# A change to a kernel

A Trainium2 kernel in raw Bass for eight cores. Each change is traced through the code before it is run; then its result is given, and at the end why.

## The inputs

From the reference program:

~~~python
D_MODEL = 1024
BATCH = 16
SEQ = 2048
DEPTH = 1
CHUNK = 64
Q_BLOCK = 128
N_MEM = 256
EPS = 1e-5
NEG_INF = -1e30
D_MIX = D_MODEL
MLA_HEADS = 8
MLA_NOPE = 64
MLA_ROPE = 32
MLA_V = 64
MLA_Q_RANK = 256
MLA_KV_RANK = 128
ROPE_THETA = 10000.0
SSD_HEADS = 8
SSD_HEADDIM = 64
SSD_INNER = SSD_HEADS * SSD_HEADDIM
SSD_GROUPS = 2
SSD_STATE = 128
SSD_CONV = 4
SSD_CONV_DIM = SSD_INNER + 2 * SSD_GROUPS * SSD_STATE
DT_MIN = 0.001
DT_MAX = 0.1
IN_COLS = MLA_Q_RANK + MLA_KV_RANK + MLA_ROPE + SSD_INNER + SSD_CONV_DIM + SSD_HEADS
XA_HEADS = 4
XA_HEAD_DIM = D_MODEL // XA_HEADS
N_EXPERT_GROUPS = 4
EXPERTS_PER_GROUP = 8
N_EXPERTS = N_EXPERT_GROUPS * EXPERTS_PER_GROUP
TOP_K = 2
D_EXPERT = 256
DEEPNORM_ALPHA = (2.0 * DEPTH) ** 0.25
DEEPNORM_BETA = (8.0 * DEPTH) ** -0.25
kernel_name = "hybrid_mla_ssd_hmoe_deepnorm"
def setup_inputs(seed: int = 0) -> dict:
    key = jax.random.key(seed)
    ks = jax.random.split(key, 40)
    L = DEPTH
    def nrm(k, shape, fan_in, scale=1.0):
        return jax.random.normal(k, shape, jnp.float32) * (scale * fan_in ** -0.5)
    def gain(k, n):
        return 1.0 + 0.02 * jax.random.normal(k, (L, n), jnp.float32)
    def small(k, shape):
        return 0.01 * jax.random.normal(k, shape, jnp.float32)
    dt0 = jnp.exp(jax.random.uniform(ks[9], (L, SSD_HEADS), jnp.float32,
                                     minval=math.log(DT_MIN), maxval=math.log(DT_MAX)))
    return {
        "x": jax.random.normal(ks[0], (BATCH, SEQ, D_MODEL), jnp.float32),
        "mem": jax.random.normal(ks[1], (BATCH, N_MEM, D_MODEL), jnp.float32),
        "w_in": nrm(ks[2], (L, D_MODEL, IN_COLS), D_MODEL),
        "mla_q_norm": gain(ks[3], MLA_Q_RANK),
        "w_q_up": nrm(ks[4], (L, MLA_Q_RANK, MLA_HEADS * (MLA_NOPE + MLA_ROPE)), MLA_Q_RANK),
        "mla_kv_norm": gain(ks[5], MLA_KV_RANK),
        "w_kv_up": nrm(ks[6], (L, MLA_KV_RANK, MLA_HEADS * (MLA_NOPE + MLA_V)), MLA_KV_RANK),
        "ssd_conv_w": nrm(ks[7], (L, SSD_CONV, SSD_CONV_DIM), SSD_CONV),
        "ssd_conv_b": small(ks[8], (L, SSD_CONV_DIM)),
        "ssd_dt_bias": dt0 + jnp.log(-jnp.expm1(-dt0)),
        "ssd_a_log": jnp.log(jax.random.uniform(ks[10], (L, SSD_HEADS), jnp.float32,
                                                minval=1.0, maxval=16.0)),
        "ssd_d": 1.0 + 0.1 * jax.random.normal(ks[11], (L, SSD_HEADS), jnp.float32),
        "ssd_norm": gain(ks[12], SSD_INNER),
        "w_out": nrm(ks[13], (L, D_MIX, D_MODEL), D_MIX, DEEPNORM_BETA),
        "ln1_g": gain(ks[14], D_MODEL),
        "ln1_b": small(ks[15], (L, D_MODEL)),
        "xa_wq": nrm(ks[16], (L, D_MODEL, D_MODEL), D_MODEL),
        "xa_wk": nrm(ks[17], (L, D_MODEL, D_MODEL), D_MODEL),
        "xa_wv": nrm(ks[18], (L, D_MODEL, D_MODEL), D_MODEL, DEEPNORM_BETA),
        "xa_wo": nrm(ks[19], (L, D_MODEL, D_MODEL), D_MODEL, DEEPNORM_BETA),
        "ln2_g": gain(ks[20], D_MODEL),
        "ln2_b": small(ks[21], (L, D_MODEL)),
        "router_group_w": nrm(ks[22], (L, D_MODEL, N_EXPERT_GROUPS), D_MODEL),
        "router_group_b": small(ks[23], (L, N_EXPERT_GROUPS)),
        "router_expert_w": nrm(ks[24], (L, D_MODEL, N_EXPERTS), D_MODEL),
        "router_expert_b": small(ks[25], (L, N_EXPERTS)),
        "expert_w_gate": nrm(ks[26], (L, N_EXPERTS, D_MODEL, D_EXPERT), D_MODEL),
        "expert_w_up": nrm(ks[27], (L, N_EXPERTS, D_MODEL, D_EXPERT), D_MODEL),
        "expert_w_down": nrm(ks[28], (L, N_EXPERTS, D_EXPERT, D_MODEL), D_EXPERT, DEEPNORM_BETA),
        "ln3_g": gain(ks[29], D_MODEL),
        "ln3_b": small(ks[30], (L, D_MODEL)),
    }
~~~

## The kernel

This version passes the check below. Parts that the changes do not touch are left out, as marked.

~~~python
import numpy as np
from contextlib import ExitStack
import concourse.bass as bass
import concourse.mybir as mybir
from concourse.bass_utils import run_bass_kernel_spmd
F32 = mybir.dt.float32
BF16 = mybir.dt.bfloat16
AF = mybir.ActivationFunctionType
ALU = mybir.AluOpType
N_CORES = 8
SEQ = 2048
D = 1024
NT = SEQ // 128
NG = SEQ // 512
ALPHA = 2.0 ** 0.25
# ... lines 16 to 25 stand in the diff
        self.eng = {"pe": nc.tensor, "act": nc.scalar, "dve": nc.vector, "pool": nc.gpsimd, "sp": nc.sync}
        self.sem = {k: es.enter_context(nc.semaphore("s_" + k)) for k in ("pe", "act", "dve", "pool")}
        self.cnt = {k: 0 for k in self.sem}
        self.dsem = [es.enter_context(nc.semaphore("d%d" % i)) for i in range(n_dma)]
        self.dcnt = [0] * n_dma
        n_cast = 16
        self.qslots = {"sp": list(range(0, (n_dma - n_cast) // 2)), "pool": list(range((n_dma - n_cast) // 2, n_dma - n_cast)),
                       "cast": list(range(n_dma - n_cast, n_dma))}
        self.qnext = {"sp": 0, "pool": 0, "cast": 0}
        self.seen = {}
        self.bregs = {}
    def _semof(self, key):
        return self.sem[key] if isinstance(key, str) else self.dsem[key]
    def _need(self, eng, reads, writes):
        need = {}
        def add(k, v):
# ... lines 42 to 48 stand in the diff
            if need.get(k, 0) < v:
                need[k] = v
# ... lines 51 to 56 stand in the diff
            for k, v in t.r.items():
                add(k, v)
        return need
    def _wait(self, eng, key, val):
        if self.seen.get((eng, key), 0) >= val:
            return
        self.eng[eng].wait_ge(self._semof(key), val)
        self.seen[(eng, key)] = val
    def _waits(self, eng, reads, writes):
        for k, v in self._need(eng, reads, writes).items():
            self._wait(eng, k, v)
# ... lines 68 to 75 left out
    def op(self, eng, reads, writes, emit):
        need = self._need(eng, reads, writes)
        keys = list(need)
        attach = keys[-1] if keys else None
        for k in keys[:-1]:
            self._wait(eng, k, need[k])
        r = emit()
        first, last = (r[0], r[-1]) if isinstance(r, list) else (r, r)
        if attach is not None:
            first._wait_ge(self._semof(attach), need[attach])
            self.seen[(eng, attach)] = need[attach]
        self.cnt[eng] += 1
        last.then_inc(self.sem[eng], 1)
        self._commit((eng, self.cnt[eng]), reads, writes)
    def dma(self, q, out, in_, reads=(), writes=(), out_off=None, in_off=None, bound=None, slots=None, cond=None):
        self._waits(q, reads, writes)
# ... lines 92 to 110 left out
    def barrier(self, engines=("pe", "act", "dve", "pool", "sp"), full=False):
        skip = () if full else set(self.qslots["cast"])
        for e in engines:
            for k in self.sem:
                if self.cnt[k] > 0:
                    self._wait(e, k, self.cnt[k])
# ... lines 117 to 119 left out
def v3(ap, b):
    return ap.rearrange("p (a b) -> p a b", b=b)
def build(n_seq=2, stop_after=None, dumps=()):
    nc = bass.Bass("TRN2", target_bir_lowering=False)
    def din(name, shape):
        return nc.dram_tensor(name, list(shape), F32, kind="ExternalInput").ap()
# ... lines 126 to 160 left out
    NTOK = n_seq * SEQ
    NTI = (2 * NTOK) // 128 + 31
# ... lines 163 to 171 left out
    YS = nc.dram_tensor("YS", [NTI * 128, D], BF16, kind="Internal").ap()
# ... lines 173 to 180 left out
    with es:
        S = Sched(nc, es)
        def sb(name, shape, dt):
            return es.enter_context(nc.sbuf_tensor(name, list(shape), dt))
        ident_bf = sb("ident_bf", [128, 128], BF16)
        ones_bf = sb("ones_bf", [128, 128], BF16)
        ones_f = sb("ones_f", [128, 128], F32)
        tri_f = sb("tri_f", [128, 128], F32)
# ... lines 189 to 200 left out
        dcol = sb("dcol_s", [128, 4], F32)
        ncol = sb("ncol_s", [128, 4], F32)
        rb = sb("rb_s", [128, 36], F32)
        rw = sb("rw_s", [128, 8 * 36], BF16)
        small = sb("small", [128, 512], F32)
# ... lines 206 to 222 left out
        tC = T()
        tLN = T()
        tSmall = T()
        A = sb("arenaA", [128, 16384], BF16)
        H = sb("arenaH", [128, 16384], F32)
        K = sb("arenaK", [128, 16384], BF16)
        W = sb("arenaW", [128, 24576], BF16)
        lnst = sb("lnst", [128, 64], F32)
# ... lines 231 to 237 stand in the diff
                self.ap = ap
                self.toks = toks
            @property
            def bf(self):
                return self.ap.bitcast(BF16)
        busy = set()
        def ps1(hold=False):
            b = pstate["b"]
            while b in busy:
                b = (b + 1) % 8
            pstate["b"] = (b + 1) % 8
            bk_ = Bank(PS[b // 2][:, (b % 2) * 512:(b % 2) * 512 + 512], [PT_[b]])
            bk_.idx = [b]
            if hold:
                busy.add(b)
            return bk_
        def ps2(hold=False):
# ... lines 255 to 265 left out
        def psrel(bk_):
            for b in bk_.idx:
                busy.discard(b)
        def Wf(lo, hi):
            return W[:, lo:hi].bitcast(F32)
# ... lines 271 to 274 left out
        def dump(name, ap, toks):
            if name in dump_d:
                S.dma("pool", out=dump_d[name], in_=ap, reads=toks)
# ... lines 278 to 305 left out
        def rstd_from(dst, src, scale, reads, writes, eps=EPS):
            S.op("act", reads, writes, lambda: nc.scalar.activation(out=dst, in_=src, func=AF.Ln, scale=scale, bias=eps))
            S.op("act", [], writes, lambda: nc.scalar.activation(out=dst, in_=dst, func=AF.Exp, scale=-0.5))
# ... lines 309 to 336 left out
        catT = v3(K[:, :], SEQ)
        hview = v3(H[:, :], D)
        tH2D = [T() for _ in range(GT)]
        for s in range(n_seq):
# ... lines 341 to 410 left out
            xsT = v3(Hb(4096, 8192), SEQ)
            BT = v3(Hb(8192, 10240), SEQ)
            CT = v3(Hb(10240, 12288), SEQ)
            cqT = v3(Hb(12288, 14336), SEQ)
            ckvT = Hb(14336, 15360)
            kpe = Hb(15360, 16384)
            tZ, tXs, tB, tCt, tCq, tCkv, tKpe = T(), T(), T(), T(), T(), T(), T()
# ... lines 418 to 426 left out
            for tg in range(NG):
                cols = slice(tg * 512, (tg + 1) * 512)
# ... lines 429 to 438 left out
                bk = ps1()
# ... lines 440 to 445 left out
                ba, bb = ps1(), ps1()
# ... lines 447 to 457 left out
            for c in range(8):
# ... lines 459 to 465 left out
                for tg in range(NG):
                    p_, a_ = pre[tg % 2], acc[tg % 2]
                    tp, ta = tPre[tg % 2], tAcc[tg % 2]
                    bx = ps1()
# ... lines 470 to 486 left out
            S.op("act", [tDt], [tDt], lambda: nc.scalar.activation(out=dt_tok[:], in_=dt_tok[:], func=AF.Ln, bias=1.0))
            if stop_after == "P2":
                dump("cqT", cqT[:, 0, :], [tCq])
                dump("ckvT", ckvT, [tCkv])
                dump("kpe", kpe, [tKpe])
                dump("zs", zs[:, 0, :], [tZ])
                dump("xsT", xsT[:, 0, :], [tXs])
                dump("BT", BT[:, 0, :], [tB])
                dump("dt", dt_tok[:], [tDt])
                break
            S.barrier(engines=("act", "dve", "pool", "sp"))
# ... lines 498 to 617 stand in the diff
                    homes = [(W, 20544, 24576), (W, 14592, 16448), (LNGB, 0, 2048), (LNBB, 0, 2048)]
                for nm_, sz in (("R", 2048), ("E", 1024), ("xdt", 512), ("B", 256), ("DEC", 1024), ("xdte", 512), ("c0", 256),
                                ("M0", 512), ("M1", 512), ("C0", 512), ("C1", 512), ("c1", 256)):
                    for n_, (t_, lo, hi) in enumerate(homes):
                        if hi - lo >= sz:
                            at[nm_] = t_[:, lo:lo + sz]
# ... lines 624 to 637 stand in the diff
            prev_f = Wf(9984, 11008)
            prev_bf = W[:, 11008:11520]
# ... lines 640 to 772 stand in the diff
            S.barrier(engines=("act", "dve", "pool", "sp"))
            wout = v3(W[:, 0:8192], 1024)
            tWoL = [T() for _ in range(8)]
            for k in range(8):
                S.dma("sp", out=wout[:, k, :], in_=DWB["wout"][k * 128:(k + 1) * 128, :], reads=[tDW["wout"][k]], writes=[tWoL[k]])
            load_ln(0)
            xres = [Wf(8192, 10240), Wf(10240, 12288)]
            hbW = [W[:, 12288:13312], W[:, 13312:14336]]
            tXr, tHb = [T(), T()], [T(), T()]
            tH = [T() for _ in range(NT)]
# ... lines 783 to 807 left out
            S.barrier(engines=("act", "dve", "pool", "sp"))
# ... lines 809 to 836 left out
            for c in range(8):
                b_ = ps1()
# ... lines 839 to 1018 left out
            S.barrier(engines=("act", "dve", "pool", "sp"))
        if stop_after is None:
# ... lines 1021 to 1103 left out
            def scoped(f):
                n0 = len(nc.m.functions[0].allocations)
                f()
                for a_ in nc.m.functions[0].allocations[n0:]:
                    if isinstance(a_, mybir.Register):
                        S.eng[ENG_OF[a_.engine]].free_register(bass.RegisterHandle(a_.name, a_.engine))
            ENG_OF = {mybir.EngineType.SP: "sp", mybir.EngineType.PE: "pe"}
            def moe_w(ti):
                S._waits("sp", [tTab], [])
                for r_, o_ in zip(r_sp, (0, 96, 192)):
                    nc.sync.reg_load(r_, tabI[0:1, o_ + ti:o_ + ti + 1])
                ev = nc.sync.snap(r_sp[0], min_val=0, max_val=(NEXP - 1) * 128)
                sv = nc.sync.snap(r_sp[1], min_val=0, max_val=(NB - 1) * 6144)
                cv = nc.sync.snap(r_sp[2], min_val=0, max_val=1)
                S.dma("sp", out=W[:, bass.ds(sv, 6144)], in_=WEB[bass.ds(ev, 128), :], writes=[tEw[ti % NB]], cond=cv)
# ... lines 1119 to 1122 left out
            def moe_x(ti):
                S.dma("pool", out=xg[ti % 4], in_=XB[:, :], in_off=xidx[:, ti:ti + 1], bound=NTOK - 1, reads=[tXi], writes=[tXg[ti % 4]])
# ... lines 1125 to 1136 left out
            def moe_TH(ti):
                i = ti % 2
                pb = ps1()
                S.op("pe", [tHd[i], tC], pb.toks, lambda: [nc.tensor.transpose(
                    pb.bf[:, k * 128:(k + 1) * 128], hdn[i][:, k * 128:(k + 1) * 128], ident_bf[:]) for k in range(2)])
                S.op("dve", pb.toks, [tHt_[i]], lambda: nc.vector.tensor_copy(out=hdT[i], in_=v3(pb.bf[:, 0:256], 128)))
            def moe_D(ti):
                i = ti % 2
                bd2 = ps2()
                S.op("pe", [tHt_[i], tEw[ti % NB]], bd2.toks, lambda: [nc.tensor.matmul(
                    bd2.ap[:, hf * 512:(hf + 1) * 512], hdT[i][:, fc, :], W[:, bass.ds(wslot[ti] + (4096 + fc * 1024 + hf * 512), 512)],
# ... lines 1148 to 1154 stand in the diff
            moe_reg(0)
            moe_TR(0)
            moe_TR(1)
            tmpP = v3(A[:, 0:GT * 128].bitcast(F32), 32)
            posf = A[:, GT * 128:GT * 128 + GT * 4].bitcast(F32)
            posI = mo_i[:, 0:GT * 2]
            pq = lambda f: S.op("dve", [tM, tRk, tP], [tP], f)
            npre = 8
            h2a = [A[:, i * 2048:(i + 1) * 2048].bitcast(F32) for i in range(npre)]
# ... lines 1164 to 1172 stand in the diff
                if ti + 2 < NTI:
                    moe_TR(ti + 2)
# ... lines 1175 to 1180 stand in the diff
                    pq(lambda: V_.reduce_sum(out=posf, in_=tmpP, axis=AXX_))
                    pq(lambda: V_.tensor_tensor(out=posI, in0=RK[:], in1=posf, op=ALU.subtract))
                    pq(lambda: V_.tensor_scalar_mul(out=G12[:], in0=G12[:], scalar1=1.0 / ALPHA))
                    for g in range(min(npre, (n_seq - 1) * NT)):
                        S.dma("sp", out=h2a[g], in_=H2D[g * 128:(g + 1) * 128, :], reads=[tP, tM, tH2D[g]], writes=[tH2[g], tP, tM])
            scoped(lambda: moe_D(NTI - 1))
            for g in range(npre, (n_seq - 1) * NT):
                S.dma("sp", out=h2w[g - npre], in_=H2D[g * 128:(g + 1) * 128, :], reads=[tH2D[g]], writes=[tH2[g]] + tEw)
            S.barrier(engines=("pool",))
            NYB = 8
# ... lines 1191 to 1200 left out
            def comb_prefetch(i):
                gt = order[i]
                for k in range(2):
                    S.dma("pool", out=ybuf[i % NYB][k], in_=YS[:, :], in_off=posI[:, gt * 2 + k:gt * 2 + k + 1], bound=NTI * 128 - 1,
                          reads=[tP], writes=[tYb[i % NYB][k]])
            def comb_gen(i):
                gt = order[i]
                hh, th = h2_of(gt), tH2[gt]
# ... lines 1209 to 1246 left out
        S.barrier(engines=("sp",), full=True)
# ... lines 1248 to 1280 left out
    dcol = np.stack([sd[pair * 2 + (np.arange(128) // 64)] for pair in range(4)], axis=1)
    ncol = g("ssd_norm").reshape(4, 128).T
# ... lines 1283 to 1316 left out
~~~

## The check

Each version is built for the chip and then run in the instruction-level simulator with its race detector on. The run must end, and the outputs must be finite and agree with the reference within bounds. A version can fail by a data race, a semaphore race, a deadlock, NaN or inf, wrong values, a read of memory that it has not written, or a refusal by the build. The simulator fills memory that was never written with NaN and refuses most reads of bytes that still belong to an earlier tile.

## Change 1, to the kernel above

~~~diff
--- before.py
+++ after.py
@@ -16,10 +16,11 @@
 EPS = 1e-5
 NEXP = 32
 class T:
-    __slots__ = ("w", "r")
-    def __init__(self):
+    __slots__ = ("w", "r", "p")
+    def __init__(self, p=False):
         self.w = None
         self.r = {}
+        self.p = p
 class Sched:
     def __init__(self, nc, es, n_dma=80):
         self.nc = nc
@@ -42,7 +43,7 @@
             if k == eng:
                 if eng == "pe":
                     return
-                if self.cnt[eng] - v >= 4:
+                if self.cnt[eng] - v >= 16:
                     return
             if self.seen.get((eng, k), 0) >= v:
                 return
@@ -51,6 +52,10 @@
         for t in reads:
             if t.w is not None:
                 add(*t.w)
+            if t.p:
+                for k, v in t.r.items():
+                    if k != eng:
+                        add(k, v)
         for t in writes:
             if t.w is not None:
                 add(*t.w)
@@ -231,7 +236,7 @@
         tLNS = [T() for _ in range(4)]
         lnstate = {"i": 0}
         PS = [es.enter_context(nc.psum_tensor("ps%d" % i, [128, 1024], F32)) for i in range(4)]
-        PT_ = [T() for _ in range(8)]
+        PT_ = [T(True) for _ in range(8)]
         pstate = {"b": 0}
         class Bank:
             def __init__(self, ap, toks):
@@ -498,120 +503,108 @@
             qT = [A[:, i * 2048:(i + 1) * 2048] for i in range(2)]
             kT = [A[:, (2 + i) * 2048:(3 + i) * 2048] for i in range(2)]
             Vaug = [v3(A[:, (4 + i) * 2048:(5 + i) * 2048], 128) for i in range(2)]
-            PTb = [A[:, 12288 + i * 512:12288 + (i + 1) * 512] for i in range(3)]
+            NPT = 4
+            PTb = [A[:, 12288 + i * 512:12800 + i * 512] for i in range(3)] + [A[:, 15872:16384]]
             rdb = A[:, 13824:14848].bitcast(F32)
             t1 = [Wf(0, 1024), A[:, 14848:15872].bitcast(F32)]
             t2 = [Wf(1024, 2048), Wf(13568, 14592)]
-            tQ, tK, tV, tPT = [T(), T()], [T(), T()], [T(), T()], [T(), T(), T()]
+            tQ, tK, tV, tPT = [T(), T()], [T(), T()], [T(), T()], [T() for _ in range(NPT)]
             tT1, tT2, tRd = [T(), T()], [T(), T()], T()
             tCat = [T() for _ in range(8)]
             S.op("dve", [], [tV[0]], lambda: nc.vector.memset(Vaug[0][:, :, 64:128], 1.0))
             S.op("dve", [], [tV[1]], lambda: nc.vector.memset(Vaug[1][:, :, 0:64], 1.0))
             SCALE = 96.0 ** -0.5
-            pstate_pt = {"i": 0}
+            def bank():
+                while len(busy) == 8:
+                    yield
+                return ps1(hold=True)
             def qkv_head(h):
                 hp = h % 2
                 q_h, k_h, V_h = qT[hp], kT[hp], Vaug[hp]
                 tq, tk, tv = tQ[hp], tK[hp], tV[hp]
+                vo = 0 if hp == 0 else 64
                 for tg in range(NG):
                     cols = slice(tg * 512, (tg + 1) * 512)
-                    S.op("dve", [tKpe], [tk], lambda: nc.vector.tensor_copy(out=k_h[64:96, cols], in_=kpe[64:96, cols]))
-                    yield
                     tt1, tt2 = tT1[tg % 2], tT2[tg % 2]
                     u1, u2 = t1[tg % 2], t2[tg % 2]
-                    ba = ps1(hold=True)
+                    ba = yield from bank()
                     S.op("pe", [tWs, tCq], ba.toks, lambda: [nc.tensor.matmul(
                         ba.ap[0:96, :], wq_s[:, r, h * 96:(h + 1) * 96], cqT[:, r, cols], start=(r == 0), stop=(r == 1)) for r in range(2)])
                     yield
                     S.op("dve", ba.toks + [tC], [tt1], lambda: nc.vector.tensor_tensor(out=u1[0:96, :], in0=ba.ap[0:96, :], in1=cc[0:96, cols], op=ALU.mult))
                     psrel(ba)
-                    bb = ps1(hold=True)
+                    bb = yield from bank()
                     S.op("pe", [tWs, tCq], bb.toks, lambda: [nc.tensor.matmul(
                         bb.ap[0:96, :], wq_sw[:, r, h * 96:(h + 1) * 96], cqT[:, r, cols], start=(r == 0), stop=(r == 1)) for r in range(2)])
                     yield
                     S.op("dve", bb.toks + [tC], [tt2], lambda: nc.vector.tensor_tensor(out=u2[0:96, :], in0=bb.ap[0:96, :], in1=ss[0:96, cols], op=ALU.mult))
                     psrel(bb)
-                    bk = ps1(hold=True)
+                    bk = yield from bank()
                     S.op("pe", [tWs, tCkv], bk.toks, lambda: nc.tensor.matmul(
                         bk.ap[0:64, :], wkv_s[:, h * 128:h * 128 + 64], ckvT[:, cols], start=True, stop=True))
+                    yield
                     S.op("dve", [tt1, tt2], [tq], lambda: nc.vector.tensor_tensor(out=q_h[0:96, cols], in0=u1[0:96, :], in1=u2[0:96, :], op=ALU.add))
                     yield
                     S.op("dve", bk.toks, [tk], lambda: nc.vector.tensor_copy(out=k_h[0:64, cols], in_=bk.ap[0:64, :]))
                     psrel(bk)
+                    S.op("dve", [tKpe], [tk], lambda: nc.vector.tensor_copy(out=k_h[64:96, cols], in_=kpe[64:96, cols]))
                     yield
-                vo = 0 if hp == 0 else 64
-                for half in range(2):
-                    bv = ps1()
-                    S.op("pe", [tWs, tCkv], bv.toks, lambda: [nc.tensor.matmul(
-                        bv.ap[:, j * 64:(j + 1) * 64], ckvT[:, (half * 8 + j) * 128:(half * 8 + j + 1) * 128],
-                        wkv_s[:, h * 128 + 64:(h + 1) * 128], start=True, stop=True) for j in range(8)])
-                    S.op("dve", bv.toks, [tv], lambda: nc.vector.tensor_copy(out=V_h[:, half * 8:(half + 1) * 8, vo:vo + 64], in_=v3(bv.ap, 64)))
-                    yield
-            def attn_head(h):
+                    if tg % 2 == 1:
+                        half = tg // 2
+                        bv = yield from bank()
+                        S.op("pe", [tWs, tCkv], bv.toks, lambda: [nc.tensor.matmul(
+                            bv.ap[:, j * 64:(j + 1) * 64], ckvT[:, (half * 8 + j) * 128:(half * 8 + j + 1) * 128],
+                            wkv_s[:, h * 128 + 64:(h + 1) * 128], start=True, stop=True) for j in range(8)])
+                        yield
+                        S.op("dve", bv.toks, [tv], lambda: nc.vector.tensor_copy(out=V_h[:, half * 8:(half + 1) * 8, vo:vo + 64], in_=v3(bv.ap, 64)))
+                        psrel(bv)
+                        yield
+            items = [(h, g, kj) for h in range(8) for g in range(NG) for kj in range(4 * g + 4)]
+            sbank, obank = {}, {}
+            LOOK, LAG = 2, 2
+            def drain(bo, h, g):
+                orow = slice(0, 64) if h % 2 == 0 else slice(64, 128)
+                drow = slice(64, 128) if h % 2 == 0 else slice(0, 64)
+                S.op("act", bo.toks, [tRd], lambda: nc.scalar.activation(out=rdb[drow, :], in_=bo.ap[drow, :], func=AF.Ln))
+                yield
+                S.op("act", [tRd], [tRd], lambda: nc.scalar.activation(out=rdb[drow, :], in_=rdb[drow, :], func=AF.Exp, scale=-1.0))
+                yield
+                S.op("dve", bo.toks + [tRd], [tCat[h // 2]], lambda: nc.vector.tensor_tensor(
+                    out=catT[orow, h // 2, g * 512:(g + 1) * 512], in0=bo.ap[orow, :], in1=rdb[drow, :], op=ALU.mult))
+                psrel(bo)
+                yield
+            def emit_S(i):
+                h, g, kj = items[i]
                 hp = h % 2
-                q_h, k_h, V_h = qT[hp], kT[hp], Vaug[hp]
-                tq, tk, tv = tQ[hp], tK[hp], tV[hp]
-                orow = slice(0, 64) if hp == 0 else slice(64, 128)
-                drow = slice(64, 128) if hp == 0 else slice(0, 64)
-                items = [(g, kj) for g in range(NG) for kj in range(4 * g + 4)]
-                sbank = {}
-                bo_of = {}
-                def emit_S(i):
-                    g, kj = items[i]
-                    c0 = max(0, kj - 4 * g) * 128
-                    if g not in bo_of:
-                        bo_of[g] = ps1(hold=True)
-                    b_ = ps1(hold=True)
-                    sbank[i] = b_
-                    S.op("pe", [tq, tk], b_.toks, lambda: nc.tensor.matmul(
-                        b_.ap[:, c0:512], k_h[0:96, kj * 128:(kj + 1) * 128], q_h[0:96, g * 512 + c0:(g + 1) * 512], start=True, stop=True))
-                LOOK = 2
-                for i in range(min(LOOK, len(items))):
-                    emit_S(i)
-                for i, (g, kj) in enumerate(items):
-                    nk = 4 * g + 4
-                    c0 = max(0, kj - 4 * g) * 128
-                    b_ = sbank.pop(i)
-                    pt, tpt = PTb[pstate_pt["i"] % 3], tPT[pstate_pt["i"] % 3]
-                    pstate_pt["i"] += 1
-                    S.op("act", b_.toks, [tpt], lambda: nc.scalar.activation(out=pt[:, c0:512], in_=b_.ap[:, c0:512], func=AF.Exp, scale=SCALE))
-                    psrel(b_)
-                    if kj >= 4 * g:
-                        S.op("dve", [], [tpt], lambda: nc.vector.memset(pt[64:128, c0:c0 + 64], 0.0))
-                    if i + LOOK < len(items):
-                        emit_S(i + LOOK)
-                    bo = bo_of[g]
-                    S.op("pe", [tpt, tv], bo.toks, lambda: nc.tensor.matmul(
-                        bo.ap[:, c0:512], V_h[:, kj, :], pt[:, c0:512], start=(kj == 0), stop=(kj == nk - 1)))
-                    if kj == nk - 1:
-                        S.op("act", bo.toks, [tRd], lambda: nc.scalar.activation(out=rdb[drow, :], in_=bo.ap[drow, :], func=AF.Ln))
-                        S.op("act", [tRd], [tRd], lambda: nc.scalar.activation(out=rdb[drow, :], in_=rdb[drow, :], func=AF.Exp, scale=-1.0))
-                        S.op("dve", bo.toks + [tRd], [tCat[h // 2]], lambda: nc.vector.tensor_tensor(
-                            out=catT[orow, h // 2, g * 512:(g + 1) * 512], in0=bo.ap[orow, :], in1=rdb[drow, :], op=ALU.mult))
-                        psrel(bo)
-                    yield
-            def p4_gen():
-                for _ in qkv_head(0):
-                    pass
-                for h in range(8):
-                    nxt = qkv_head(h + 1) if h + 1 < 8 else None
-                    for n_, _ in enumerate(attn_head(h)):
-                        if nxt is not None and n_ % 2 == 1:
-                            if next(nxt, "done") == "done":
-                                nxt = None
-                        yield
-                    if nxt is not None:
-                        for _ in nxt:
-                            pass
-            if stop_after == "P4":
-                for _ in p4_gen():
-                    pass
-                dump("cat_attn", catT[:, 0:4, :], tCat)
-                break
+                c0 = max(0, kj - 4 * g) * 128
+                b_ = ps1(hold=True)
+                sbank[i] = b_
+                S.op("pe", [tQ[hp], tK[hp]], b_.toks, lambda: nc.tensor.matmul(
+                    b_.ap[:, c0:512], kT[hp][0:96, kj * 128:(kj + 1) * 128], qT[hp][0:96, g * 512 + c0:(g + 1) * 512], start=True, stop=True))
+            def emit_exp(i):
+                h, g, kj = items[i]
+                c0 = max(0, kj - 4 * g) * 128
+                b_ = sbank.pop(i)
+                pt, tpt = PTb[i % NPT], tPT[i % NPT]
+                S.op("act", b_.toks, [tpt], lambda: nc.scalar.activation(out=pt[:, c0:512], in_=b_.ap[:, c0:512], func=AF.Exp, scale=SCALE))
+                psrel(b_)
+                if kj >= 4 * g:
+                    S.op("dve", [], [tpt], lambda: nc.vector.memset(pt[64:128, c0:c0 + 64], 0.0))
+            def emit_PV(i, side):
+                h, g, kj = items[i]
+                hp = h % 2
+                c0 = max(0, kj - 4 * g) * 128
+                pt, tpt = PTb[i % NPT], tPT[i % NPT]
+                if kj == 0:
+                    obank[(h, g)] = ps1(hold=True)
+                bo = obank[(h, g)]
+                S.op("pe", [tpt, tV[hp]], bo.toks, lambda: nc.tensor.matmul(
+                    bo.ap[:, c0:512], Vaug[hp][:, kj, :], pt[:, c0:512], start=(kj == 0), stop=(kj == 4 * g + 3)))
+                if kj == 4 * g + 3:
+                    side.append(drain(obank.pop((h, g)), h, g))
             def ssd_set(i):
                 so = 16 if i == 0 else 64
                 at = {}
-                o = 2048
                 if i == 0:
                     homes = [(W, 2048, 9984)]
                 else:
@@ -624,14 +617,13 @@
                             homes[n_] = (t_, lo + sz, hi)
                             break
                 fl = lambda k: at[k].bitcast(F32)
-                d = dict(
+                return dict(
                     adt=small[:, so:so + 8], acs_sb=small[:, so + 8:so + 16], dte=small[:, so + 16:so + 24],
                     cdk=small[:, so + 24:so + 32], dd=small[:, so + 32:so + 40], nacs=small[:, so + 40:so + 48],
                     R=fl("R"), E=fl("E"), DEC=fl("DEC"), Mfin=[at["M0"], at["M1"]], CexpT=[at["C0"], at["C1"]],
                     xdt=at["xdt"], xdte=at["xdte"], Btok=at["B"], cbm=[fl("c0"), fl("c1")],
-                    tAdt=T(), tSm2=T(), tR=T(), tE=T(), tDec=T(), tXdt=T(), tXdte=T(), tBtok=T(), tCbm=T(),
+                    tAdt=T(), tSm2=T(), tR=[T(), T()], tE=T(), tDec=T(), tXdt=T(), tXdte=T(), tBtok=T(), tCbm=[T(), T()], tCdk=T(),
                     tMf=[T(), T()], tCe=[T(), T()])
-                return d
             LNGB = lng[:].bitcast(BF16)
             LNBB = lnb[:].bitcast(BF16)
             SB = [ssd_set(0), ssd_set(1)]
@@ -640,133 +632,213 @@
             yz = Wf(11520, 12544)
             sq = W[:, 12544:13056]
             rstd_g = Wf(13056, 13312)
-            yv = Wf(13312, 13568)
-            tPrevF, tPrevB, tYv, tYz, tSq2, tRg = T(), T(), T(), T(), T(), T()
+            yv = [Wf(13312, 13568), small[:, 112:240]]
+            tPrevF, tPrevB, tYv, tYz, tSq2, tRg = T(), T(), [T(), T()], [T(), T()], [T(), T()], T()
             S.op("dve", [], [tPrevF], lambda: nc.vector.memset(prev_f, 0.0))
             S.op("dve", [], [tPrevB], lambda: nc.vector.memset(prev_bf, 0.0))
             def ssd_stage1(c):
                 B_ = SB[c % 2]
                 adt, acs_sb, dte, cdk, dd, nacs = B_["adt"], B_["acs_sb"], B_["dte"], B_["cdk"], B_["dd"], B_["nacs"]
                 R, E, DEC, Mfin, CexpT, xdt, xdte, Btok, cbm = (B_[k] for k in ("R", "E", "DEC", "Mfin", "CexpT", "xdt", "xdte", "Btok", "cbm"))
-                tAdt, tSm2, tR, tE, tDec, tXdt, tXdte, tBtok, tCbm, tMf, tCe = (B_[k] for k in (
-                    "tAdt", "tSm2", "tR", "tE", "tDec", "tXdt", "tXdte", "tBtok", "tCbm", "tMf", "tCe"))
+                tAdt, tSm2, tR, tE, tDec, tXdt, tXdte, tBtok, tCbm, tMf, tCe, tCdk = (B_[k] for k in (
+                    "tAdt", "tSm2", "tR", "tE", "tDec", "tXdt", "tXdte", "tBtok", "tCbm", "tMf", "tCe", "tCdk"))
                 tsl = slice(c * 128, (c + 1) * 128)
                 dtc = dt_tok[:, c * 8:(c + 1) * 8]
+                bx = yield from bank()
                 S.op("dve", [tDt, tC], [tAdt], lambda: nc.vector.tensor_tensor(out=adt, in0=dtc, in1=a_bc[:], op=ALU.mult))
-                bx = ps1()
-                S.op("pe", [tXs, tC], bx.toks, lambda: [nc.tensor.transpose(
-                    bx.bf[:, j * 128:(j + 1) * 128], xsT[:, j, tsl], ident_bf[:]) for j in range(4)])
+                S.op("pe", [tXs, tB, tC], bx.toks, lambda: [nc.tensor.transpose(
+                    bx.bf[:, j * 128:(j + 1) * 128], (xsT[:, j, tsl] if j < 4 else BT[:, j - 4, tsl]), ident_bf[:]) for j in range(6)])
+                yield
                 S.op("dve", bx.toks + [tDt], [tXdt], lambda: nc.vector.tensor_tensor(
                     out=v3(xdt, 64), in0=v3(bx.bf[:, 0:512], 64), in1=dtc.unsqueeze(2).to_broadcast([128, 8, 64]), op=ALU.mult))
-                bb_ = ps1()
-                S.op("pe", [tB, tC], bb_.toks, lambda: [nc.tensor.transpose(
-                    bb_.bf[:, g * 128:(g + 1) * 128], BT[:, g, tsl], ident_bf[:]) for g in range(2)])
-                S.op("act", bb_.toks, [tBtok], lambda: nc.scalar.copy(out=Btok, in_=bb_.bf[:, 0:256]))
-                yield
-                ba_ = ps1()
-                S.op("pe", [tAdt, tC], ba_.toks, lambda: [
-                    nc.tensor.matmul(ba_.ap[:, 0:8], tri_f[:], adt, start=True, stop=True),
-                    nc.tensor.matmul(ba_.ap[:, 8:16], ones_f[:], adt, start=True, stop=True)])
-                S.op("act", ba_.toks, [tSm2], lambda: nc.scalar.copy(out=acs_sb, in_=ba_.ap[:, 0:8]))
-                S.op("dve", ba_.toks + [tSm2], [tSm2], lambda: nc.vector.tensor_tensor(out=dd, in0=ba_.ap[:, 8:16], in1=acs_sb, op=ALU.subtract))
-                S.op("act", [tSm2], [tSm2], lambda: nc.scalar.activation(out=dte, in_=dd, func=AF.Exp))
-                S.op("act", ba_.toks, [tSm2], lambda: nc.scalar.activation(out=cdk, in_=ba_.ap[:, 8:16], func=AF.Exp))
-                S.op("dve", [tSm2], [tSm2], lambda: nc.vector.tensor_scalar_mul(out=nacs, in0=acs_sb, scalar1=-1.0))
-                yield
-                S.op("dve", [tXdt, tSm2], [tXdte], lambda: nc.vector.tensor_tensor(
+                for g in range(2):
+                    S.op("dve", [tAdt, tC], [tR[g]], lambda: nc.vector.tensor_tensor(
+                        out=v3(R[:, g * 512:(g + 1) * 512], 128), in0=tri_f[:].unsqueeze(1).to_broadcast([128, 4, 128]),
+                        in1=adt[:, g * 4:(g + 1) * 4].unsqueeze(2).to_broadcast([128, 4, 128]), op=ALU.mult))
+                    yield
+                S.op("act", bx.toks, [tBtok], lambda: nc.scalar.copy(out=Btok, in_=bx.bf[:, 512:768]))
+                S.op("pe", [tAdt, tC], bx.toks, lambda: [
+                    nc.tensor.matmul(bx.ap[:, 0:8], tri_f[:], adt, start=True, stop=True),
+                    nc.tensor.matmul(bx.ap[:, 8:16], ones_f[:], adt, start=True, stop=True)])
+                yield
+                S.op("dve", bx.toks, [tSm2], lambda: nc.vector.tensor_copy(out=acs_sb, in_=bx.ap[:, 0:8]))
+                S.op("dve", [], [tSm2], lambda: nc.vector.tensor_scalar_mul(out=nacs, in0=bx.ap[:, 0:8], scalar1=-1.0))
+                S.op("dve", bx.toks, [tSm2], lambda: nc.vector.tensor_tensor(out=dd, in0=bx.ap[:, 8:16], in1=acs_sb, op=ALU.subtract))
+                bA = yield from bank()
+                S.op("pe", [tR[0], tC], bA.toks, lambda: nc.tensor.matmul(bA.ap, ones_f[:], R[:, 0:512], start=True, stop=True))
+                yield
+                S.op("act", [tSm2], [tCdk], lambda: nc.scalar.activation(out=dte, in_=dd, func=AF.Exp))
+                S.op("act", bx.toks, [tCdk], lambda: nc.scalar.activation(out=cdk, in_=bx.ap[:, 8:16], func=AF.Exp))
+                S.op("pe", [tB, tCt], bx.toks, lambda: [nc.tensor.matmul(
+                    bx.ap[:, 256 + g * 128:384 + g * 128], BT[:, g, tsl], CT[:, g, tsl], start=True, stop=True) for g in range(2)])
+                yield
+                S.op("dve", [tXdt, tCdk], [tXdte], lambda: nc.vector.tensor_tensor(
                     out=v3(xdte, 64), in0=v3(xdt, 64), in1=dte.unsqueeze(2).to_broadcast([128, 8, 64]), op=ALU.mult))
-                S.op("dve", [tAdt, tC], [tR], lambda: nc.vector.tensor_tensor(
-                    out=v3(R, 128), in0=tri_f[:].unsqueeze(1).to_broadcast([128, 8, 128]),
-                    in1=adt.unsqueeze(2).to_broadcast([128, 8, 128]), op=ALU.mult))
+                S.op("act", bx.toks, [tCbm[0]], lambda: nc.scalar.copy(out=cbm[0], in_=bx.ap[:, 256:384]))
+                S.op("act", bx.toks, [tCbm[1]], lambda: nc.scalar.copy(out=cbm[1], in_=bx.ap[:, 384:512]))
+                psrel(bx)
                 yield
                 for g in range(2):
-                    bc = ps1()
-                    S.op("pe", [tB, tCt], bc.toks, lambda: nc.tensor.matmul(bc.ap[:, 0:128], BT[:, g, tsl], CT[:, g, tsl], start=True, stop=True))
-                    S.op("act", bc.toks, [tCbm], lambda: nc.scalar.copy(out=cbm[g], in_=bc.ap[:, 0:128]))
-                    bA = ps1(hold=True)
-                    S.op("pe", [tR, tC], bA.toks, lambda: nc.tensor.matmul(bA.ap, ones_f[:], R[:, g * 512:(g + 1) * 512], start=True, stop=True))
-                    yield
-                    S.op("act", bA.toks, [tDec], lambda: nc.scalar.activation(out=DEC, in_=bA.ap, func=AF.Exp))
                     for hh in range(4):
-                        S.op("dve", bA.toks + [tC, tDec, tSm2], [tE], lambda: nc.vector.scalar_tensor_tensor(
+                        S.op("dve", bA.toks + [tC, tSm2], [tE], lambda: nc.vector.scalar_tensor_tensor(
                             out=E[:, hh * 128:(hh + 1) * 128], in0=bA.ap[:, hh * 128:(hh + 1) * 128],
                             scalar=nacs[:, g * 4 + hh:g * 4 + hh + 1], in1=negmask[:, 0:128], op0=ALU.add, op1=ALU.add))
+                        if hh % 2 == 1:
+                            yield
+                    S.op("act", bA.toks, [tDec], lambda: nc.scalar.activation(out=DEC, in_=bA.ap, func=AF.Exp))
+                    psrel(bA)
                     S.op("act", [tE], [tE], lambda: nc.scalar.activation(out=E, in_=E, func=AF.Exp))
-                    psrel(bA)
+                    if g == 0:
+                        bA = yield from bank()
+                        S.op("pe", [tR[1], tC], bA.toks, lambda: nc.tensor.matmul(bA.ap, ones_f[:], R[:, 512:1024], start=True, stop=True))
                     yield
-                    S.op("dve", [tE, tCbm], [tMf[g]], lambda: nc.vector.tensor_tensor(
-                        out=v3(Mfin[g], 128), in0=v3(E, 128), in1=cbm[g].unsqueeze(1).to_broadcast([128, 4, 128]), op=ALU.mult))
                     S.op("dve", [tDec, tCt], [tCe[g]], lambda: nc.vector.tensor_tensor(
                         out=v3(CexpT[g], 128), in0=v3(DEC, 128), in1=CT[:, g, tsl].unsqueeze(1).to_broadcast([128, 4, 128]), op=ALU.mult))
+                    yield
+                    S.op("dve", [tE, tCbm[g]], [tMf[g]], lambda: nc.vector.tensor_tensor(
+                        out=v3(Mfin[g], 128), in0=v3(E, 128), in1=cbm[g].unsqueeze(1).to_broadcast([128, 4, 128]), op=ALU.mult))
                     yield
             def ssd_stage2(c):
                 B_ = SB[c % 2]
                 cdk, Mfin, CexpT, xdt, xdte, Btok = (B_[k] for k in ("cdk", "Mfin", "CexpT", "xdt", "xdte", "Btok"))
-                tSm2, tXdt, tXdte, tBtok, tMf, tCe = (B_[k] for k in ("tSm2", "tXdt", "tXdte", "tBtok", "tMf", "tCe"))
+                tCdk, tXdt, tXdte, tBtok, tMf, tCe = (B_[k] for k in ("tCdk", "tXdt", "tXdte", "tBtok", "tMf", "tCe"))
                 tsl = slice(c * 128, (c + 1) * 128)
-                for pair in range(4):
-                    g = pair // 2
-                    by = ps1()
-                    for hp in range(2):
-                        h = pair * 2 + hp
-                        hh = h % 4
-                        rows = slice(hp * 64, hp * 64 + 64)
-                        tp_ = None if hp == 0 else (0, 64)
-                        S.op("pe", [tXdt, tMf[g], tPrevB, tCe[g]], by.toks, lambda: [
-                            nc.tensor.matmul(by.ap[rows, 0:128], xdt[:, h * 64:(h + 1) * 64], Mfin[g][:, hh * 128:(hh + 1) * 128],
-                                             start=True, stop=False, tile_position=tp_),
-                            nc.tensor.matmul(by.ap[rows, 0:128], prev_bf[:, h * 64:(h + 1) * 64], CexpT[g][:, hh * 128:(hh + 1) * 128],
-                                             start=False, stop=True, tile_position=tp_)])
-                    S.op("dve", by.toks + [tXs, tC], [tYv], lambda: nc.vector.scalar_tensor_tensor(
-                        out=yv, in0=xsT[:, pair, tsl], scalar=dcol[:, pair:pair + 1], in1=by.ap[:, 0:128], op0=ALU.mult, op1=ALU.add))
-                    S.op("dve", [tYv, tZ], [tYz], lambda: nc.vector.tensor_tensor(
-                        out=yz[:, pair * 128:(pair + 1) * 128], in0=yv, in1=zs[:, pair, tsl], op=ALU.mult))
-                    S.op("act", [tYz], [tSq2], lambda: nc.scalar.activation(
-                        out=sq[:, pair * 128:(pair + 1) * 128], in_=yz[:, pair * 128:(pair + 1) * 128], func=AF.Square))
-                    yield
-                    if pair % 2 == 1:
-                        bn_ = ps1()
-                        S.op("pe", [tSq2, tC], bn_.toks, lambda: [nc.tensor.matmul(
-                            bn_.ap[:, 0:128], ones_bf[:], sq[:, (pair - 1 + i) * 128:(pair + i) * 128], start=(i == 0), stop=(i == 1)) for i in range(2)])
-                        rstd_from(rstd_g, bn_.ap[:, 0:128], 1.0 / 256, bn_.toks, [tRg])
-                        for pp in (pair - 1, pair):
-                            S.op("dve", [tYz, tRg, tC], [tCat[4 + pp]], lambda: nc.vector.scalar_tensor_tensor(
-                                out=catT[:, 4 + pp, tsl], in0=yz[:, pp * 128:(pp + 1) * 128], scalar=ncol[:, pp:pp + 1], in1=rstd_g,
-                                op0=ALU.mult, op1=ALU.mult))
-                        yield
-                bst = ps1()
+                def mm_y(g, by):
+                    for pi in range(2):
+                        for hp in range(2):
+                            h = g * 4 + pi * 2 + hp
+                            hh = h % 4
+                            rows = slice(hp * 64, hp * 64 + 64)
+                            tp_ = None if hp == 0 else (0, 64)
+                            S.op("pe", [tXdt, tMf[g], tPrevB, tCe[g]], by.toks, lambda: [
+                                nc.tensor.matmul(by.ap[rows, pi * 128:(pi + 1) * 128], xdt[:, h * 64:(h + 1) * 64], Mfin[g][:, hh * 128:(hh + 1) * 128],
+                                                 start=True, stop=False, tile_position=tp_),
+                                nc.tensor.matmul(by.ap[rows, pi * 128:(pi + 1) * 128], prev_bf[:, h * 64:(h + 1) * 64], CexpT[g][:, hh * 128:(hh + 1) * 128],
+                                                 start=False, stop=True, tile_position=tp_)])
+                def skip(g, by, pi):
+                    pair = g * 2 + pi
+                    S.op("dve", by.toks + [tXs, tC], [tYv[pi]], lambda: nc.vector.scalar_tensor_tensor(
+                        out=yv[pi], in0=xsT[:, pair, tsl], scalar=dcol[:, pair:pair + 1], in1=by.ap[:, pi * 128:(pi + 1) * 128], op0=ALU.mult, op1=ALU.add))
+                def gate(g, pi):
+                    pair = g * 2 + pi
+                    S.op("dve", [tYv[pi], tZ], [tYz[g]], lambda: nc.vector.tensor_tensor(
+                        out=yz[:, pair * 128:(pair + 1) * 128], in0=yv[pi], in1=zs[:, pair, tsl], op=ALU.mult))
+                def square(g):
+                    S.op("act", [tYz[g]], [tSq2[g]], lambda: nc.scalar.activation(
+                        out=sq[:, g * 256:(g + 1) * 256], in_=yz[:, g * 256:(g + 1) * 256], func=AF.Square))
+                def ssum(g, by):
+                    S.op("pe", [tSq2[g], tC], by.toks, lambda: [nc.tensor.matmul(
+                        by.ap[:, 256:384], ones_bf[:], sq[:, (g * 2 + i) * 128:(g * 2 + i + 1) * 128], start=(i == 0), stop=(i == 1)) for i in range(2)])
+                def ln_(by):
+                    S.op("act", by.toks, [tRg], lambda: nc.scalar.activation(out=rstd_g, in_=by.ap[:, 256:384], func=AF.Ln, scale=1.0 / 256, bias=EPS))
+                    psrel(by)
+                def ex_():
+                    S.op("act", [tRg], [tRg], lambda: nc.scalar.activation(out=rstd_g, in_=rstd_g, func=AF.Exp, scale=-0.5))
+                def fin(g):
+                    for pp in (g * 2, g * 2 + 1):
+                        S.op("dve", [tYz[g], tRg, tC], [tCat[4 + pp]], lambda: nc.vector.scalar_tensor_tensor(
+                            out=catT[:, 4 + pp, tsl], in0=yz[:, pp * 128:(pp + 1) * 128], scalar=ncol[:, pp:pp + 1], in1=rstd_g,
+                            op0=ALU.mult, op1=ALU.mult))
+                b0 = yield from bank()
+                mm_y(0, b0)
+                yield
+                skip(0, b0, 0)
+                b1 = yield from bank()
+                mm_y(1, b1)
+                yield
+                skip(0, b0, 1)
+                yield
+                gate(0, 0)
+                gate(0, 1)
+                yield
+                square(0)
+                skip(1, b1, 0)
+                yield
+                ssum(0, b0)
+                skip(1, b1, 1)
+                yield
+                ln_(b0)
+                gate(1, 0)
+                gate(1, 1)
+                yield
+                ex_()
+                bst = yield from bank()
                 S.op("pe", [tBtok, tXdte], bst.toks, lambda: [nc.tensor.matmul(
                     bst.ap[:, g * 256:(g + 1) * 256], Btok[:, g * 128:(g + 1) * 128], xdte[:, g * 256:(g + 1) * 256],
                     start=True, stop=True) for g in range(2)])
-                S.op("dve", [tSm2], [tPrevF], lambda: nc.vector.tensor_tensor(
+                S.op("dve", [tCdk], [tPrevF], lambda: nc.vector.tensor_tensor(
                     out=v3(prev_f, 64), in0=v3(prev_f, 64), in1=cdk.unsqueeze(2).to_broadcast([128, 8, 64]), op=ALU.mult))
+                yield
+                square(1)
                 S.op("dve", bst.toks, [tPrevF], lambda: nc.vector.tensor_tensor(out=prev_f, in0=prev_f, in1=bst.ap, op=ALU.add))
+                psrel(bst)
+                yield
+                fin(0)
                 S.op("act", [tPrevF], [tPrevB], lambda: nc.scalar.copy(out=prev_bf, in_=prev_f))
-                yield
+                ssum(1, b1)
+                yield
+                ln_(b1)
+                yield
+                ex_()
+                yield
+                fin(1)
+                yield
+            def adv(gen):
+                return gen is not None and next(gen, "done") != "done"
             def p5_gen():
                 yield from ssd_stage1(0)
                 for c in range(NT):
-                    ga = ssd_stage1(c + 1) if c + 1 < NT else iter(())
+                    ga = ssd_stage1(c + 1) if c + 1 < NT else None
                     gb = ssd_stage2(c)
-                    a_alive = b_alive = True
-                    while a_alive or b_alive:
-                        if a_alive and next(ga, "done") == "done":
-                            a_alive = False
-                        if b_alive and next(gb, "done") == "done":
-                            b_alive = False
+                    while ga is not None or gb is not None:
+                        if not adv(gb):
+                            gb = None
+                        if not adv(ga):
+                            ga = None
                         yield
-            g4, g5 = p4_gen(), p5_gen()
-            alive = {"4": True, "5": True}
-            def step(gen, key, n):
-                for _ in range(n):
-                    if alive[key]:
-                        try:
-                            next(gen)
-                        except StopIteration:
-                            alive[key] = False
-            while alive["4"] or alive["5"]:
-                step(g4, "4", 2)
-                step(g5, "5", 1)
+            g5 = p5_gen()
+            nxt = qkv_head(0)
+            while nxt is not None:
+                if not adv(nxt):
+                    nxt = None
+                adv(g5)
+            side = []
+            NI = len(items)
+            per = NI // 8
+            def fill(i):
+                nonlocal_nxt = nx["q"]
+                if nonlocal_nxt is not None and i % per != 0 and not adv(nonlocal_nxt):
+                    nx["q"] = None
+                for d_ in list(side):
+                    if not adv(d_):
+                        side.remove(d_)
+                if not adv(g5):
+                    nx["5"] = False
+            nx = {"q": None, "5": True}
+            for i in range(-LOOK, NI + LAG):
+                if i >= 0 and i % per == 0 and i < NI and i // per + 1 < 8:
+                    nx["q"] = qkv_head(i // per + 1)
+                if i + LOOK < NI and (i + LOOK) % per == 0 and i >= 0:
+                    while nx["q"] is not None:
+                        if not adv(nx["q"]):
+                            nx["q"] = None
+                        else:
+                            for d_ in list(side):
+                                if not adv(d_):
+                                    side.remove(d_)
+                if 0 <= i < NI:
+                    emit_exp(i)
+                if i + LOOK < NI:
+                    while len(busy) == 8:
+                        fill(i)
+                    emit_S(i + LOOK)
+                if i >= LAG:
+                    while len(busy) == 8 and items[i - LAG][2] == 0:
+                        fill(i)
+                    emit_PV(i - LAG, side)
+                fill(i)
+            while side or nx["5"]:
+                fill(NI)
             if stop_after == "P5":
                 dump("cat_ssd", catT[:, 4:8, :], tCat)
                 break
@@ -1148,7 +1220,7 @@
                     start=(fc == 0), stop=(fc == 1)) for hf in range(2) for fc in range(2)])
                 yb, ty = Ysb[ti % 3], tY[ti % 3]
                 S.op("act", bd2.toks, [ty], lambda: nc.scalar.copy(out=yb, in_=bd2.ap))
-                S.dma("sp", out=YS[ti * 128:(ti + 1) * 128, :], in_=yb, reads=[ty])
+                S.dma("act", out=YS[ti * 128:(ti + 1) * 128, :], in_=yb, reads=[ty], slots="sp")
             for ti in range(3):
                 scoped(lambda: moe_w(ti))
                 moe_x(ti)
@@ -1164,9 +1236,6 @@
             h2w = [W[:, i * 2048:(i + 1) * 2048].bitcast(F32) for i in range(NT - npre)]
             tH2 = [T() for _ in range(GT)]
             for ti in range(NTI):
-                if ti + 3 < NTI:
-                    scoped(lambda: moe_w(ti + 3))
-                    moe_x(ti + 3)
                 if ti + 1 < NTI:
                     moe_reg(ti + 1)
                 scoped(lambda: moe_GU(ti))
@@ -1175,6 +1244,9 @@
                 if ti > 0:
                     scoped(lambda: moe_D(ti - 1))
                     nc.tensor.free_register(wslot[ti - 1].val)
+                if ti + 3 < NTI:
+                    scoped(lambda: moe_w(ti + 3))
+                    moe_x(ti + 3)
                 moe_TH(ti)
                 if ti == 4:
                     pq(lambda: V_.tensor_tensor(out=tmpP, in0=v3(ONE[:], 32), in1=Fv.unsqueeze(1).to_broadcast([128, GT * 2, 32]), op=ALU.mult))
~~~

### Trace

1. Hunks in order.
- `T` gains `p`; `_need` raises the same-engine window from 4 to 16 and makes readers of a `p` token wait on other engines' readers; `PT_` become `T(True)`.
- Attention: fourth `PTb` at `A[:, 15872:16384]`, `bank()` generator, reordered `qkv_head`, global `items`, `drain`, `emit_S`, `emit_exp`, `emit_PV`.
- SSD: tokens `tR`, `tCbm`, `tYv`, `tYz`, `tSq2` split, new `tCdk`, second `yv` at `small[:, 112:240]`; stage 1 packs three uses into bank `bx`; stage 2 rewritten; new driver with `fill`.
- MoE: the `YS` store moves to queue "act" with `slots="sp"`; `moe_w`/`moe_x(ti + 3)` move behind `moe_D(ti - 1)`.

2. Scheduler. Both changes only add waits, always on counts of instructions already emitted, so they form no cycle. The `p` rule serialises ScalarE and VectorE readers of one bank, which the Trainium skill, page PSUM — Partial Sum Buffer, lists as a collision. It works only where the reader names the bank token.

3. Space. `PTb[0..2]` end at 13824, `rdb` takes 13824:14848, `t1[1]` 14848:15872, `PTb[3]` 15872:16384: disjoint, ending at the size of `A`. In `small`, set 0 uses 16:64, set 1 64:112, `yv[1]` 112:240. Other users of `small` are in left-out lines; barriers bracket the phase.

4. Attention indices. NI = 8 × (4+8+12+16) = 320, per = 40. `emit_exp(i)` writes `PTb[i % 4]`, last read by `emit_PV(i-4)` at trip i-2; `emit_PV(i-2)` reads slot (i-2) % 4 in trip i. No slot is overwritten early. For kj ≥ 4g only columns c0:512 are written and read.

5. Is `Vaug` overwritten before its last reader is emitted? `qkv_head(h+1)` starts at i = 40h, while `emit_PV` of head h-1 (same parity) is still due at i = 40h and 40h+1. `fill` skips the generator when `i % per == 0`; at 40h+1 `emit_PV` precedes the trailing `fill`. The V copy is more than a dozen yields in, so even extra `fill` calls from the busy loop do not plausibly reach it. Q and K of head h-1 were last read by `emit_S` at i = 40h-3. At i = 40h+38 the generator is run out before `emit_S(40(h+1))`. Closed by the skip in `fill`, by `emit_PV` preceding the trailing `fill`, and by the yields before the V copy.

6. Can two `drain` generators share `rdb`? A drain needs three advances; the next is appended at least four items later (h+1, g=0 after h, g=3), and each trip calls `fill` once. The DVE multiply is emitted before the next Ln, which waits through `tRd.r`. Partitions: `in0` is PSUM, `in1` SBUF, as in the removed code, so no two SBUF inputs start apart.

7. Bank budget. Held at once: S up to 2, O up to 2, qkv 1, stage 1 two (`bx`, `bA`), stage 2 two (`b0`,`b1`, then `b1`,`bst`): 9 against 8. Does build loop for ever? In `while len(busy) == 8: fill(i)` every holder advances. With S 2, O 1 and no drain, 5 banks remain for qkv 1, stage 1 two, stage 2 two, which never blocks all. In the run-out loop `g5` stands still with at most 4; S holds 2; O holds 1 plus a drain that is advanced there, leaving one free for qkv. The loop ends. At the tail `fill(NI)` finishes `side` and `g5`.

8. Stage 1, `bx`. Transposes write bf16 columns 0:768 (bytes 0:1536 of 2048). DVE reads 0:512 into `xdt`, ScalarE 512:768 into `Btok`, both naming `bx.toks`. The cumsum matmuls write fp32 0:16 with `bx.toks` as write, so they wait for both readers. Every group has `start=True, stop=True`, so clearing of written-bits harms nothing.

9. The three DVE ops after the cumsum. Let n be the count of the `acs_sb` copy: it reads `bx.toks` and waits on PE. The next, `S.op("dve", [], [tSm2], ... out=nacs, in0=bx.ap[:, 0:8]`, reads the bank without the token. Is it unordered against the PE write? It writes `tSm2`, whose writer is dve n; difference 0 < 16, so it waits for n to complete, and n waited for PE. Ordered. Against ScalarE's earlier read of `bx` (`Btok`): PE waited on it, so the chain covers it too. Against later accesses: op n+2 (`dd`) names `bx.toks` and writes `tSm2`, so it waits for n+1; it records read n+2 on the token. ScalarE's `cdk` read waits n+2 through the `p` rule (already seen through `tSm2` for `dte`), and the PE write at 256:512 waits on the DVE and ScalarE readers. The undeclared read is enclosed on both sides.

10. Rest of stage 1. `dte`, `cdk` are under `tCdk`; `xdte` reads `tCdk`. The `acs_sb` copy of chunk c+2, emitted ahead of `dd`, is ordered after the ScalarE reader in `tSm2.r`. `bA` for g=0: four DVE reads, then the ScalarE Exp, which waits for DVE through `p`. `psrel(bA)` follows emission; `bA` is rebound only afterwards, and lambdas run at once. For g=1 the `E` writes wait on `tE` (writer ScalarE, reader `Mfin[0]`); `DEC` waits on the `CexpT[0]` reader. Set c % 2 is reused at c+2 only after stage 2 of c is fully emitted.

11. Stage 2 accumulation. In `mm_y` each group's two matmuls are consecutive; pi=1's start clears bits after pi=0 finished, data stays. `ssum` writes columns 256:384 after both `skip` reads of that bank were emitted (`skip(0,b0,1)` before `ssum(0,b0)`, `skip(1,b1,1)` before `ssum(1,b1)`) and waits on them by token.

12. Stage 2 buffers. `gate(0, pi)` reads `yv[pi]` before `skip(1, b1, pi)` rewrites it; `tYv[pi].r` orders that. `rstd_g`: `ln_(b0)`, `ex_()`, `fin(0)`, then `ln_(b1)`, which waits on the `fin(0)` readers in `tRg.r`. Both `mm_y` calls read `prev_bf` before the ScalarE copy updates it, waiting on `tPrevB.r`. `square(1)` precedes `ssum(1)`. The update order multiply-by-`cdk`, add `bst`, copy is kept.

13. MoE. ScalarE is a legal HWDGE issuer according to the Trainium skill, page DMA: Bandwidth & Descriptors. `_waits("act", [ty])` waits on the copy itself, difference 0. Both issuers now rotate through the "sp" slots; the slot reuse lines of `dma` are left out. Moving `moe_w(ti + 3)` behind `moe_D(ti - 1)` places it after more readers of `tEw` and still before `moe_reg(ti + 3)` at trip ti+2; `moe_x(ti + 3)` precedes `moe_TR(ti + 3)` at trip ti+1. `NB` is in left-out lines.

14. Weighing. No printed line leads to a fault. The riskiest new access is the `nacs` read of `bx.ap[:, 0:8]` with empty reads; it is closed by the shared `[tSm2]` write token on the copy before and the subtract after. Residual risks are the DMA slots shared by two queues and the tight bank count. The forecast is a pass.

Verdict before the run: it passes the check (chance of passing: 72 in 100).

### Result

The version passed the check. It also gave the right result on a Trainium2 chip.

## Why change 1 passed

A near version failed with a data race:

~~~text
PsumBankConflict: PSUM bank conflict (core 0): DVE READ(ps3) and the earlier Activation READ(ps3) both use PSUM bank 6, partitions 0-31, and nothing orders them: the earlier instruction is Activation instruction #152 and engine DVE is only synchronized with Activation instructions through #151.
Prior Instruction I-1882 : ACT TensorCopy wait:S[s_pe]>=114 out=[dt.bfloat16@arenaW_set+5632:[[24576, 128], [1, 256]]] in=[dt.bfloat16@ps3_set+512:[[2048, 128], [1, 256]]]  update:S[s_act]++1
[cut]
~~~

From that version to this one:

~~~diff
--- before.py
+++ after.py
@@ -17,8 +17,9 @@
 NEXP = 32
 class T:
-    __slots__ = ("w", "r")
-    def __init__(self):
+    __slots__ = ("w", "r", "p")
+    def __init__(self, p=False):
         self.w = None
         self.r = {}
+        self.p = p
 class Sched:
     def __init__(self, nc, es, n_dma=80):
@@ -43,5 +44,5 @@
                 if eng == "pe":
                     return
-                if self.cnt[eng] - v >= 4:
+                if self.cnt[eng] - v >= 16:
                     return
             if self.seen.get((eng, k), 0) >= v:
@@ -52,4 +53,8 @@
             if t.w is not None:
                 add(*t.w)
+            if t.p:
+                for k, v in t.r.items():
+                    if k != eng:
+                        add(k, v)
         for t in writes:
             if t.w is not None:
@@ -232,5 +237,5 @@
         lnstate = {"i": 0}
         PS = [es.enter_context(nc.psum_tensor("ps%d" % i, [128, 1024], F32)) for i in range(4)]
-        PT_ = [T() for _ in range(8)]
+        PT_ = [T(True) for _ in range(8)]
         pstate = {"b": 0}
         class Bank:
~~~

The weakest place is bank `bx` in `ssd_stage1`, which now serves two reading engines. The transposes fill `bx.bf` columns 0:768; VectorE reads `bx.bf[:, 0:512]` into `xdt` and ScalarE reads `bx.bf[:, 512:768]` into `Btok`. Both list `bx.toks` as reads, and without `p` the loop `for t in reads` waits on the writer `t.w` alone.

The rule comes from the Trainium skill, page PSUM — Partial Sum Buffer: two engines on one bank and quadrant collide, read against read and disjoint columns included. The message agrees.

The near version's prior instruction fits the `Btok` copy: a ScalarE copy of 256 bf16 columns from offset 512 of `ps3`, bank 6, waiting on `s_pe` only. The printed text cuts the DVE instruction; it is likely the `xdt` multiply, emitted earlier with no semaphore between the two. In the kernel before the change these reads were on separate banks, `bx` and `bb_`.

The lines that keep it right are `PT_ = [T(True) for _ in range(8)]` and `if t.p: for k, v in t.r.items(): if k != eng: add(k, v)`. They make the `Btok` copy wait for the DVE reader recorded on the bank token. They also order the `DEC` Exp after the four `E` reads of `bA`, where `tDec` was dropped from the reads. Whether the window of 16 is needed: not run separately.

The trace in hindsight. Step 5 miscounts: without bank waits the first V copy in `qkv_head` follows eleven yields (five for each of two `tg`, one after the `bv` matmuls), not more than a dozen; its conclusion stands. Step 7's "every holder advances" is too wide: `fill` advances the generators and drains, not the S banks or an O bank still accumulating, which its count of 5 remaining banks does allow for. Step 2 decided it: the `p` rule serialises ScalarE and VectorE readers of one bank; steps 9 and 10 applied it to `cdk` and `DEC`. Step 8 noted that the `xdt` and `Btok` reads both name `bx.toks` but did not say that `p` is what orders this pair, the likely one in the near version's message. Steps 2 and 9 rested on the left-out `_commit`; step 3 on left-out users of `small`; step 13 on the left-out `dma` slot lines and `NB`; step 5's "do not plausibly reach it" was an estimate. The result settles these for this build: it ends despite 9 possible holders on 8 banks, and the shared "sp" slots raised no race.

To carry over. When a change packs several results into one PSUM bank that ScalarE and VectorE both read, check that the dependency tracker orders reader against reader on that bank, since a writer-only wait leaves them concurrent even on disjoint columns. Also check each read that omits the bank token for another token enclosing it.
